# A change to a kernel

A Trainium2 kernel in raw Bass. Each change is traced through the code before it is run; then its result is given, and at the end why.

## The inputs

From the reference program:

~~~python
D_MODEL = 1024
BATCH = 1
SEQ = 256
DEPTH = 2
N_A_LAYERS = (DEPTH + 1) // 2
N_B_LAYERS = DEPTH // 2
DIFF_HEAD_DIM = 64
DIFF_V_DIM = 2 * DIFF_HEAD_DIM
DIFF_HEADS = D_MODEL // DIFF_V_DIM
MOBA_HEAD_DIM = 64
MOBA_HEADS = D_MODEL // MOBA_HEAD_DIM
MOBA_BLOCK = 256
MOBA_TOPK = 3
D_FF = 4 * D_MODEL
REL_BUCKETS = 32
REL_MAX_DIST = 128
REL_HEADS = 2 * DIFF_HEADS
Q_BLOCK = 128
DEEPNORM_ALPHA = (2 * DEPTH) ** 0.25
DEEPNORM_BETA = (8 * DEPTH) ** -0.25
LN_EPS = 1e-5
DEPTH_2 = 1
RET_HEADS = 4
RET_DK = 256
RET_DV = 256
RET_CHUNK = 128
MLA_HEADS = 8
MLA_NOPE = 128
MLA_ROPE = 64
MLA_V = 128
MLA_Q_LORA = 384
MLA_KV_LORA = 256
ATTN_BLOCK = 128
ROPE_THETA = 10000.0
N_GROUPS = 4
EXPERTS_PER_GROUP = 8
TOP_K = 2
D_EXPERT = 256
EPS = 1e-6
RET_QK_W = RET_HEADS * RET_DK
RET_V_W = RET_HEADS * RET_DV
MLA_V_W = MLA_HEADS * MLA_V
SPLITS = [RET_QK_W, RET_QK_W, RET_V_W, RET_V_W, MLA_Q_LORA, MLA_KV_LORA, MLA_ROPE, D_MODEL, D_MODEL]
IN_W = sum(SPLITS)
def setup_inputs(seed=0):
    out = dict(first_inputs(seed))
    for name, value in second_inputs(seed + 1).items():
        if name != "x":
            out[name + "_2"] = value
    return out
def setup_inputs(seed=0):
    import zlib
    import numpy as np
    out = dict(_drawn_inputs(seed))
    spreads = {}
    factors = {'lam_a': 8.0,
     'subln_a': 7.066,
     'b_ada_2': 2.784,
     'norm1_2': 6.261,
     'norm2_2': 4.839,
     'q_norm_2': 8.0,
     'kv_norm_2': 8.0,
     'b_grp_2': 6.046,
     'b_exp_2': 5.93,
     'final_norm_2': 2.834}
    for name, (base, spread) in spreads.items():
        noise = np.random.default_rng([zlib.crc32(name.encode()), seed]).standard_normal(out[name].shape)
        drawn = base * np.exp(spread * noise) if base else spread * noise
        out[name] = __import__('jax').numpy.asarray(drawn.astype(out[name].dtype))
    for name, factor in factors.items():
        out[name] = (out[name] * factor).astype(out[name].dtype)
    return out
~~~

## The kernel

This version passes the check below. Parts that the changes do not touch are left out, as marked.

~~~python
import math
from contextlib import ExitStack
import numpy as np
import concourse.bass as bass
from concourse import mybir
D = 1024
KT = D // 128
SEQ = 256
QT = SEQ // 128
D_FF = 4096
PAIRS = D_FF // 256
RING = 4
# ... lines 13 to 18 left out
EXPERTS = 32
SLOTS = 32
ROUNDS = SEQ // SLOTS
QUADS = EXPERTS // 4
CHUNKS = ROUNDS * QUADS
# ... lines 24 to 53 left out
B_RV = 111
B_RG = 115
B_GR = 119
B_GM = 123
B_RO = 127
B_MO = 131
B_WO = 135
# ... lines 61 to 80 left out
def program(nc, A):
# ... lines 82 to 84 left out
    with ctx:
        def sb(name, shape, dt=f32):
            return ctx.enter_context(nc.sbuf_tensor(name, shape, dt))
# ... lines 88 to 98 left out
        h_tm = sb("h_tm", [128, QT, D])
        with nc.sbuf_tensor("u_rows", [128, QT, D], f32) as u_rows:
# ... lines 101 to 105 left out
        q_t = sb("q_t", [128, KT, SEQ])
        o_tm = sb("o_tm", [128, QT, D])
        big = sb("big", [128, 6144])
        scr = sb("scr", [128, 2, 1536])
        mod = sb("mod", [128, 6144])
# ... lines 111 to 115 left out
        with nc.sbuf_tensor("chunk_tabs", [128, 8 + 72], i32) as chunk_tabs:
            tabs = chunk_tabs
        vec = sb("vec", [128, 128])
        modc = sb("modc", [128, 2, 8])
# ... lines 120 to 125 left out
        brow = sb("brow", [1, 64])
# ... lines 127 to 130 left out
        rstd = sb("rstd", [128, 8])
# ... lines 132 to 136 left out
        def con(name, rows=128):
            if name in LATE_AT:
                a, b = LATE_AT[name]
                if name == "mask":
                    return late_mask
                return stage[:, :, :].rearrange("p a b -> p (a b)")[:, a:b]
            a, b = CONST_AT[name]
            return consts[0:rows, a:b]
# ... lines 145 to 147 left out
        bias = big[:, 0:4096].rearrange("p (h k) -> p h k", h=16)
# ... lines 149 to 159 left out
        merged = q_t[:, :, :].rearrange("p (q a) t -> p q (a t)", q=2)
        lat = o_tm[:, :, 0:896]
        lat_t = scr[:, 1, 0:1280].rearrange("p (c t) -> p c t", c=5)
        st_ret = scr[:, 0, :].rearrange("p (h k) -> p h k", h=4)
        o_mla = mod[:, 0:2048].rearrange("p (q n) -> p q n", q=2)
        xe = k_t
        room = [0, 0]
        def carve(part, *dims):
            size = math.prod(dims)
            at = room[part]
            room[part] += size
            assert room[part] <= 1536
            names = "abc"[:len(dims)]
            piece = scr[:, part, at:at + size]
            if len(dims) == 1:
                return piece
            pattern = f"p ({' '.join(names)}) -> p {' '.join(names)}"
            return piece.rearrange(pattern, **dict(zip(names[:-1], dims[:-1])))
        sel, gsel = (carve(0, QT, 128) for _ in range(2))
        hid_e = carve(0, 256)
        silu_e = carve(0, 256)
        turned = carve(0, 512)
        y_hi, y_lo = (x_lo[:, 4 * i:4 * i + 4, :].rearrange("p (a b) t -> p a (b t)", a=2) for i in range(2))
        place_t = hid_hi[:, 0, 0, :]
        w3_slots = [stage[:, :, :].rearrange("p a b -> p (a b)"), mod[:, 0:2048], big[:, 0:2048], big[:, 2048:4096]]
        w2_slots = [big[:, 4096:6144], v_tm[:, :, :].rearrange("p a b -> p (a b)"), mod[:, 2048:4096],
                    o_tm[:, :, :].rearrange("p a b -> p (a b)")]
        upto = carve(1, QUADS, QUADS)
        steps_of = carve(1, QUADS, ROUNDS)
        limits, most, counts = (carve(1, 8) for _ in range(3))
        tabs_f = carve(1, 8 + 72)
        base_f = carve(1, 72)
        shift_f = carve(1, 72)
        passed = q_t[:, 0:3, :].rearrange("p a b -> p (a b)")[:, 0:576].rearrange("p (i s) -> p i s", s=QUADS)
        lg_groups = carve(1, QT, 4)
# ... lines 195 to 201 stand in the diff
        now = sb("now", [128, 8])
        gate_now = sb("gate_now", [128, 8])
        slot_gate = sb("slot_gate", [128, 1])
        warm = sb("warm", [128, 1])
        squares = scr[:, 0, 0:1024]
        y_f = [k_t[:, 4 * half:4 * half + 4, 128:256] for half in range(2)]
        x_pair = x_hi, x_lo
        def tiles_of_halves():
            return [(slice(4 * half, 4 * half + 4), slice(q * 128, (q + 1) * 128)) for half in range(2)
# ... lines 211 to 216 left out
        def head_banks(c):
            return pp[:, :, :] if c >= 6 else acc[:, 2 * (c % 2):2 * (c % 2) + 2, :]
        def head_bank(c, m):
            return head_banks(c)[:, m, :]
        acc = ctx.enter_context(nc.psum_tensor("acc", [128, 4, 512], f32))
        pp = ctx.enter_context(nc.psum_tensor("pp", [128, 2, 512], f32))
        tp = ctx.enter_context(nc.psum_tensor("tp", [128, 2, 512], f32))
        ret_bank = [acc[:, i, :] for i in (0, 2, 1, 3)]
        up_bank, turn_bank, y_bank = pp[:, 0, :], pp[:, 1, :], (tp[:, 0, :], tp[:, 1, :])
        def sem(name):
            return ctx.enter_context(nc.semaphore(name))
        w_full = [sem(f"w_full{i}") for i in range(RING)]
        w1_here = [sem(f"w1_here{e}") for e in range(4)]
        ada_full = [sem(f"ada_full{i}") for i in range(2)]
        S = {n: sem(n) for n in """
            w_used half_used hi_ready lo_ready xf_ready x_split xh_ready part_ready tile_ready sq_done late_in mask_in consts_in x_in relb_in vec_in lam_in onehot_in rowsg_in rowsb_in small_in badd_in
            relb_set vecrow_set bias_mm bias_copied bias_dram bias_in vec_mm vec_done
            tp_ready tp_done tp_split x_ready v_done q_done k_done sc_ready nmax_ready exp_done attw_ready o_ready o_done
            oms_done osq_ready osq_rstd o_scaled ln_stat ln_rstd ln_out h_done up_ready relu_done hid_ready hid_used
            dve_chain act_chain pool_chain lam_ready lam_exp lam_done c_silu ada_step ada_done mod_mm mod_done modc_done
# ... lines 237 to 243 stand in the diff
        block = ctx.enter_context(nc.Block())
        def w_row_tiles(w, kt, cols):
            return w[kt * 128:(kt + 2) * 128, cols].rearrange("(k p) n -> p k n", p=128)
        def w_cols(w, cols):
            return w[:, cols].rearrange("(k p) n -> p k n", p=128)
        def raw_half(b, k):
            s = ring[:, slot_of(b), :]
            if B_C <= b < B_RQK:
# ... lines 252 to 255 left out
        def is_cols(b):
# ... lines 257 to 262 left out
            return B_RQK <= b < B_RV
# ... lines 264 to 272 left out
        def _(sp):
            def load(b, src, at=0):
                n = src.shape[1] * src.shape[2]
                if b >= RING:
                    old = b - RING
                    if is_split(old):
                        sp.wait_ge(S["lo_ready"], half_index(old, 1) + 1)
                    else:
                        sp.wait_ge(S["w_used"], whole_index(old) + 1)
                dst = ring[:, slot_of(b), 0:n].rearrange("p (k n) -> p k n", k=src.shape[1])
                sp.dma_start(dst, src).then_inc(w_full[slot_of(b)], 16)
            def cols(a, n):
                return slice(a, a + n)
            sp.dma_start(consts[:, :], A["consts"]).then_inc(S["consts_in"], 16)
            sp.dma_start(h_tm[:, :, :], A["x"][0, :, :].rearrange("(q p) n -> p q n", p=128)).then_inc(S["x_in"], 16)
            for layer in range(2):
                b = B_ATT[layer]
                wv, cv = (A["w_in_a"][0, :, :], 2048) if layer == 0 else (A["w_kv_shared"], 1024)
                wq, cq = (A["w_in_a"][0, :, :], 0) if layer == 0 else (A["w_q_b"][0, :, :], 0)
                wk, ck = (A["w_in_a"][0, :, :], 1024) if layer == 0 else (A["w_kv_shared"], 0)
                wo = A["w_out_a"][0, :, :] if layer == 0 else A["w_out_b"][0, :, :]
                for i in range(4):
                    load(b + i, w_row_tiles(wv, 2 * i, cols(cv, D)))
                for i in range(4):
                    load(b + 4 + 2 * i, w_cols(wq, cols(cq + 256 * i, 256)))
                    load(b + 5 + 2 * i, w_cols(wk, cols(ck + 256 * i, 256)))
                for i in range(4):
                    load(b + 12 + i, w_row_tiles(wo, 2 * i, cols(0, D)))
                b = B_MLP[layer]
                up = A["w_up"][layer, :, :].rearrange("(k p) n -> p k n", p=128)
                down = A["w_down"][layer, :, :]
                def up_cols(j):
                    load(b + max(2 * j - 1, 0), up[:, :, 256 * j:256 * j + 256])
                def down_rows(j):
                    load(b + min(2 * j + 2, 31), down[j * 256:(j + 1) * 256, :].rearrange("(k p) n -> p k n", p=128))
                up_cols(0)
                for j in range(PAIRS):
# ... lines 310 to 312 left out
                    if layer == 1 and j == 4:
                        for x in range(2):
                            sp.dma_start(ukv[x], A["w_ukv_2"][0, 128 * x:128 * x + 128, :]).then_inc(S["ukv_in"], 16)
            w_in = A["w_in_2"][0, :, :]
            for i in range(4):
                load(B_C + i, w_row_tiles(w_in, 2 * i, cols(4096, 704)))
            def load_rqk(i):
                load(rqk_block(i), w_cols(w_in, cols(1024 * (i % 2) + 256 * (i // 2), 256)))
            load_rqk(0)
            load_rqk(1)
            for i in range(3):
                w = A["w_uq_2"][0, i * 128:(i + 1) * 128, :].rearrange("p (h c) -> p h c", c=192)
                load(B_UQ + i, w[:, :, 0:128])
                for x in range(2):
                    sp.dma_start(ring[:, slot_of(B_UQ + i), 1024 + 256 * x:1280 + 256 * x]
                                 .rearrange("p (h c) -> p h c", h=8),
# ... lines 329 to 341 stand in the diff
            def load_part(dst, src, done):
                sp.dma_start(dst.rearrange("p (k n) -> p k n", k=src.shape[1]), src).then_inc(done, 16)
            def load_w1(s, e):
                load_part(w1_slots[:, (4 if s else 0) + e, :], w1[4 * s + e, :, :, :], w1_here[e] if s else S["w1_full"])
            def load_w3(s, e):
# ... lines 347 to 360 stand in the diff
                load_w1(0, slot_of(B_WO + i))
            sp.wait_ge(S["half_used"], half_index(B_WO + 3, 1) + 1)
            load_w2(0, 1)
            for e in range(4):
# ... lines 365 to 371 stand in the diff
                done = sp.value_load(tabs[0:1, s - 1:s], min_val=1, max_val=CHUNKS)
                sp.wait_ge(S["w3_used"], done)
                for e in range(4):
                    load_w3(s, e)
                sp.wait_ge(S["w2_used"], done)
                for e in range(4):
                    load_w2(s, e)
                if s + 1 < QUADS:
                    sp.wait_ge(S["w1_moved"], 4 * s + 1)
                    for e in range(4):
                        load_w1(s + 1, e)
            for i in range(2 * QT):
                q, half = divmod(i, 2)
                cols = slice(512 * half, 512 * half + 512)
                sp.wait_ge(S["out_ready"], i + 1)
                sp.dma_start(A["out"][0, q * 128:(q + 1) * 128, cols], h_tm[:, q, cols]).then_inc(S["out_stored"], 16)
            sp.wait_ge(S["out_stored"], 32 * QT)
        @block.gpsimd
        def _(pool):
            n = [0]
            def link(ins):
                n[0] += 1
                ins.then_inc(S["pool_chain"], 1)
                pool.wait_ge(S["pool_chain"], n[0])
            pool.memset(relb[:, :], NEG).then_inc(S["relb_set"], 1)
            pool.wait_ge(S["relb_set"], 1)
            pool.dma_start(relb[0:32, :], A["rel_bias"]).then_inc(S["relb_in"], 16)
            pool.dma_start(onehot, A["onehot"]).then_inc(S["onehot_in"], 16)
            pool.memset(vec_rows[:, :], 0.0).then_inc(S["vecrow_set"], 1)
            pool.wait_ge(S["vecrow_set"], 1)
            for name, (at, rows) in VEC.items():
                flat = A[name].rearrange("a (r n) -> (a r) n", n=128)
                pool.dma_start(vec_rows[at:at + rows, :], flat).then_inc(S["vec_in"], 16)
            pool.dma_start(lam_rows, bass.AP(A["lam_a"].tensor, 0, [[0, 128], [1, 256]])).then_inc(S["lam_in"], 16)
            pool.wait_ge(S["bias_copied"], 1)
            pool.dma_start(A["bias_dram"], bias_rows.unsqueeze(1).to_broadcast([16, COPIES, 512]))\
                .then_inc(S["bias_dram"], 16)
            pool.dma_start(brow[0:1, 0:4], A["b_grp_2"]).then_inc(S["small_in"], 16)
            pool.dma_start(brow[0:1, 4:36], A["b_exp_2"]).then_inc(S["small_in"], 16)
            link(pool.memset(mod[:, :], 0.0))
            pool.dma_start(mod[0:1, :], A["b_ada_2"]).then_inc(S["badd_in"], 16)
            pool.wait_ge(S["bias_dram"], 16)
            t = A["bias_dram"].tensor
            for a in range(GROUPS):
                src = bass.AP(t, 127 + (512 - RUN) * a, [[512 - 1, RUN], [COPIES * 512, 16], [1, 256]])
                pool.dma_start(bias[RUN * a:RUN * a + RUN, :, :], src).then_inc(S["bias_in"], 16)
            def fetch(start, end):
                for i in range(start, end):
                    k, j = divmod(i, 6)
# ... lines 421 to 442 left out
            pool.wait_ge(S["r_out"], 1)
            pool.dma_start(late_mask, A["late"][:, 2048:2432]).then_inc(S["mask_in"], 16)
# ... lines 445 to 456 left out
            pool.wait_ge(S["half_used"], half_index(B_WO + 3, 1) + 1)
# ... lines 458 to 461 left out
            pool.wait_ge(S["trips_ready"], 1)
# ... lines 463 to 471 left out
        def _(pe):
# ... lines 473 to 496 left out
            def busy(count, bank=pp[:, 1, :]):
                for _ in range(count):
                    pe.matmul(bank[:, 0:CONST_COLS], ident, consts[:, :], start=True, stop=True)
# ... lines 500 to 513 left out
            def half_ready(b, k):
                pe.wait_ge(S["lo_ready"], half_index(b, k) + 1)
# ... lines 516 to 521 left out
            def tokens_out(b, freed=None, by_tile=False, before=lambda i, j: None, cuts=(0, 512, 1024)):
# ... lines 523 to 540 left out
                if by_tile:
# ... lines 542 to 546 left out
                    last.then_inc(S["tile_ready"], 1)
# ... lines 548 to 626 left out
            turned_at = {}
# ... lines 628 to 650 left out
            def attention(layer):
                b = B_ATT[layer]
                def vectors(i, j):
                    if layer == 0 and (i, j) == (3, 0):
                        pe.wait_ge(S["vec_in"], 16 * len(VEC))
                        pe.transpose(pp[:, 1, 0:128], vec_rows[:, :], ident).then_inc(S["vec_mm"], 1)
# ... lines 657 to 799 left out
            pe.matmul(pp[0:16, 0, :], relb[:, :], onehot, start=True, stop=True).then_inc(S["bias_mm"], 1)
# ... lines 801 to 823 left out
            pe.wait_ge(S["r_row0"], 1)
            tile_to_feature_major(o_tm, 0)
            def turn_second():
                pe.wait_ge(S["r_out"], 1)
# ... lines 828 to 939 left out
            for h in range(4):
                pe.wait_ge(S["st_ready"], h + 1)
# ... lines 942 to 950 left out
            def turn_y(i, k):
                if (i, k) in ((1, 1), (2, 1)):
                    pe.wait_ge(S["yret_ready"], i)
                turn_tile(o_tm, i, k)
# ... lines 955 to 959 left out
            halves_out(B_RG, x_pair, freed="y_done")
            mod_rows(0)
            halves_out(B_GR, x_pair, freed="rg_done")
            mod_rows(1)
            halves_out(B_GM, x_pair, freed="gr_done", before=turn_y)
            mod_rows(2)
            input_split()
            halves_out(B_RO, late_pair, freed="gm_done", before=lambda i, k: turn_tile(o_mla, i, k))
            mod_rows(3)
            input_split()
            halves_out(B_MO, x_pair, freed="ret_merged",
                       before=lambda i, k: turn_half(0) if (i, k) == (3, 1) else None)
            def out_part(i, k, half, q):
                kt, tok = 2 * i + k, slice(q * 128, (q + 1) * 128)
                return product(acc[:, 2 * q + half, :], (late_pair[0][:, kt, tok], late_pair[1][:, kt, tok]),
                               w_parts(B_WO + i, k, slice(512 * half, 512 * half + 512)),
                               start=(kt == 0), stop=(kt == 7))
            input_split()
            for i in range(2):
                for half in range(2):
                    if i == 0 and half == 1:
                        pe.wait_ge(S["mla_taken"], 2 * QT)
                    elif i == 1 and half == 1:
                        turn_half(1)
                    for k in range(2):
                        half_ready(B_WO + i, k)
                        for q in range(QT):
                            last = out_part(i, k, half, q)
# ... lines 988 to 1041 stand in the diff
            pe.matmul(pp[:, 0, 32:64], con("tri"), picked[:, 1, :], start=False, stop=True)
            pe.matmul(pp[:, 0, 64:96], con("ones"), picked[:, 0, :], start=True, stop=False)
            pe.matmul(pp[:, 0, 64:96], con("ones"), picked[:, 1, :], start=False, stop=True).then_inc(S["pos_ready"], 1)
            def gather(half):
                for j in range(4):
                    f = slice(512 * half + 128 * j, 512 * half + 128 * j + 128)
                    for q in range(QT):
# ... lines 1049 to 1059 stand in the diff
                for q in tiles:
                    for y in (y_hi, y_lo):
                        last = pe.matmul(acc[:, 2 * q + half, :], place_t[:, 128 * q:128 * q + 128], y[:, half, :],
                                         start=False, stop=stop and y is y_lo)
                return last
            def up(part, weight):
                for kt in range(KT):
                    for e in range(4):
                        last = pe.matmul(up_bank[32 * e:32 * e + 32, 256 * part:256 * part + 256],
                                         xe[:, kt, 32 * e:32 * e + 32], weight(e, slice(256 * kt, 256 * kt + 256)),
                                         start=(kt == 0), stop=(kt == KT - 1))
                return last
            with pe.Fori(0, chunks) as i:
                quad = pe.value_load(tabs[0:1, bass.ds(i + 8, 1)], min_val=0, max_val=QUADS - 1)
                pe.wait_ge(S["w1_full"], 64)
                pe.wait_ge(S["w1_moved"], quad * 4 + 1)
                pe.wait_ge(S["xe_done"], i * 2 + 2)
# ... lines 1077 to 1095 left out
                for half in range(2):
                    pe.wait_ge(S["xe_done"], i * 2 + 3 + half)
                    for f in range(2):
                        for e in range(4):
                            last = pe.matmul(y_bank[half][32 * e:32 * e + 32, :],
# ... lines 1101 to 1104 left out
            pe.wait_ge(S["y0_low"], chunks + 1)
            combine(0, stop=True).then_inc(S["sums_ready"], 1)
            pe.wait_ge(S["y1_low"], chunks + 1)
# ... lines 1108 to 1110 left out
        def _(act):
# ... lines 1112 to 1141 left out
            def to_input_plain(scale=None, parts=None, count=4, out=x_hi, order=halves_of_tiles()):
                at = plain[0] % 4
                for place in (order[at:at + count] if parts is None else map(quarter, parts)):
# ... lines 1145 to 1155 left out
                    last.then_inc(S["xh_ready"], 1)
# ... lines 1157 to 1165 left out
            def high_part(b, k):
# ... lines 1167 to 1172 left out
                act.activation(shaped(high_half(b, k), raw), raw, ACT.Copy).then_inc(S["hi_ready"], 1)
# ... lines 1174 to 1187 left out
            act.activation(bias_rows, pp[0:16, 0, :], ACT.Copy).then_inc(S["bias_copied"], 1)
            high(B_ATT[0] + 1)
            def exps(n, b):
                act.wait_ge(S["nmax_ready"], n + 1)
                for m in range(2):
                    for q in range(QT):
                        cols = slice(0, 128) if q == 0 else slice(128, 384)
                        last = act.activation(prob[:, b, m, cols], prob[:, b, m, cols], ACT.Exp,
                                              bias=nmax[:, b, 2 * q + m:2 * q + m + 1],
                                              accum_out=esum[:, b, 2 * q + m:2 * q + m + 1])
                last.then_inc(S["exp_done"], 1)
            def attention(layer):
                b = B_ATT[layer]
                high(b + 2, n=2)
                if layer == 0:
                    act.wait_ge(S["vec_mm"], 1)
                    act.activation(vec[:, :], pp[:, 1, 0:128], ACT.Copy).then_inc(S["vec_done"], 1)
# ... lines 1205 to 1244 left out
                scale = lam_s[:, 1:2] if layer == 0 else None
# ... lines 1246 to 1285 left out
            def norm_root(i, q):
                act.wait_ge(S["ln_stat"], QT * i + q + 1)
                act.activation(rstd[:, q:q + 1], sr[:, q:q + 1], ACT.Sqrt).then_inc(S["ln_rstd"], 1)
# ... lines 1289 to 1304 left out
            def mlp(layer):
                b = B_MLP[layer]
                for v in range(PAIRS):
# ... lines 1308 to 1311 left out
                    act.activation(relu[:, v % 2, :], pp[:, v % 2, :], ACT.Relu).then_inc(S["relu_done"], 1)
# ... lines 1313 to 1323 left out
            def mod_rows(part):
                for half in range(2):
                    at = 2048 + 1024 * part + 512 * half
                    act.wait_ge(S["mod_mm"], 2 * part + half + 2)
                    act.activation(mod[:, at:at + 512], pp[:, half, :], ACT.Copy).then_inc(S["mod_done"], 1)
# ... lines 1329 to 1335 left out
            def mixer_root(q):
                act.wait_ge(S["r_stat"], q + 1)
                act.activation(rstd[:, 2 + q:3 + q], sr[:, 2 + q:3 + q], ACT.Sqrt).then_inc(S["r_rstd"], 1)
            def mixer_input(*halves):
                to_input(lambda f: modc[:, 1, f:f + 1], lambda f: modc[:, 0, f:f + 1], halves)
            def mixer_squares(q):
                act.wait_ge(S["rows_ready"], q + 1)
# ... lines 1343 to 1346 left out
            act.wait_ge(S["r_rstd"], 1)
            act.activation(o_tm[:, 0, :], h_tm[:, 0, :], ACT.Identity, scale=rstd[:, 2:3]).then_inc(S["r_row0"], 1)
# ... lines 1349 to 1365 left out
            act.activation(rstd[:, 0:4], sr[:, 0:4], ACT.Sqrt).then_inc(S["lat_rstd"], 1)
# ... lines 1367 to 1373 left out
            for pair in range(4):
                act.wait_ge(S["uq_ready"], pair + 1)
                act.activation(qn_t[:, 2 * pair:2 * pair + 2, :].rearrange("p a b -> p (a b)"), pp[:, pair % 2, :],
                               ACT.Copy).then_inc(S["uq_done"], 1)
            act.wait_ge(S["uq_done"], 6)
            for pair in range(4):
                act.wait_ge(S["uq_ready"], 6 + pair + 1)
                act.activation(kn_t[:, 2 * pair:2 * pair + 2, :].rearrange("p a b -> p (a b)"), pp[:, pair % 2, :],
                               ACT.Copy).then_inc(S["uq_done"], 1)
# ... lines 1383 to 1408 left out
            high(B_RG + 1)
            for h in range(4):
                act.wait_ge(S["y_ready"], h + 1)
                act.activation(o_tm[:, :, 256 * h:256 * h + 256], ret_bank[h].rearrange("p (a b) -> p a b", a=2),
                               ACT.Copy).then_inc(S["y_done"], 1)
            act.wait_ge(S["hn_stat"], 1)
            act.activation(rstd[:, :], sr[:, :], ACT.Sqrt).then_inc(S["hn_rstd"], 1)
            high(B_RG + 2, n=2)
            used(B_RG + 1)
            half_out(0, rg, ACT.Silu, S["rg_done"])
            high(B_GR, n=2)
            used(B_RG + 3)
            half_out(1, rg, ACT.Silu, S["rg_done"])
            mod_rows(0)
            high(B_GR + 2, n=2)
            used(B_GR + 1)
            half_out(0, gate_r, ACT.Sigmoid, S["gr_done"])
            high(B_GM, n=2)
            used(B_GR + 3)
            half_out(1, gate_r, ACT.Sigmoid, S["gr_done"])
            mod_rows(1)
            high(B_GM + 2)
            act.wait_ge(S["sret_ready"], 4)
            to_input_plain(count=2, out=late_pair[0])
            high(B_GM + 3)
            used(B_GM + 1)
            half_out(0, gate_m, ACT.Sigmoid, S["gm_done"])
            to_input_plain(count=2, out=late_pair[0])
            high(B_RO, n=2)
            used(B_GM + 3)
            half_out(1, gate_m, ACT.Sigmoid, S["gm_done"])
            mod_rows(2)
            high(B_RO + 2)
            to_input_plain(count=2)
            high(B_RO + 3)
            to_input_plain(count=2)
            high(B_MO, n=2)
            mod_rows(3)
            high(B_MO + 2, n=2)
            used(B_RO + 3)
            to_input_plain(count=2, out=late_pair[0], order=tiles_of_halves())
            high(B_WO, n=2)
            to_input_plain(count=2, out=late_pair[0], order=tiles_of_halves())
            high(B_WO + 2, n=2)
            def router_squares(q):
                act.wait_ge(S["res_ready"], q + 1)
                act.activation(squares, h_tm[:, q, :], ACT.Square, accum_out=sv[:, 6 + q:7 + q])\
                    .then_inc(S["sq2_done"], 1)
            def router_root(q):
# ... lines 1458 to 1487 stand in the diff
                                      accum_out=group_sum[:, q:q + 1])
# ... lines 1489 to 1505 stand in the diff
                act.wait_ge(S["xe_ready"], i * 2 + 3)
                take_gathered(0)
                act.wait_ge(S["turn_ready"], i + 1)
                act.activation(turned[:, 0:256], turn_bank[:, 0:256], ACT.Copy)
                act.activation(turned[:, 256:512], turn_bank[:, 256:512], ACT.Copy,
                               accum_out=slot_gate[:, 0:1]).then_inc(S["turned_done"], 1)
                act.wait_ge(S["xe_ready"], i * 2 + 4)
                take_gathered(1)
                act.wait_ge(S["y0_scaled"], i + 1)
                act.activation(y_hi[:, 0, :].rearrange("p (a b) -> p a b", a=4), y_f[0], ACT.Copy)\
                    .then_inc(S["y0_done"], 1)
                act.wait_ge(S["y1_scaled"], i + 1)
                act.activation(y_hi[:, 1, :].rearrange("p (a b) -> p a b", a=4), y_f[1], ACT.Copy)\
                    .then_inc(S["y1_done"], 1)
            act.activation(warm[:, :], slot_gate[:, :], ACT.Sqrt)
            for q in range(QT):
                act.wait_ge(S["r_stat"], 4 + q + 1)
                act.activation(rstd[:, q:q + 1], sr[:, q:q + 1], ACT.Sqrt).then_inc(S["r_rstd"], 1)
        @block.vector
        def _(dve):
            n = [0]
            def link(ins):
                n[0] += 1
                ins.then_inc(S["dve_chain"], 1)
                dve.wait_ge(S["dve_chain"], n[0])
# ... lines 1531 to 1538 left out
            def split_plain(scale=None, parts=None, count=4, out=x_pair, order=halves_of_tiles()):
                at = plain[0] % 4
                for place in (order[at:at + count] if parts is None else map(quarter, parts)):
                    g = PLAIN[plain[0]]
                    plain[0] += 1
                    dve.wait_ge(S["xh_ready"], plain[0])
                    hi, lo = out[0][(slice(None),) + place], out[1][(slice(None),) + place]
                    src = tp[:, g % 2, :].rearrange("p (a b) -> p a b", a=hi.shape[1])
                    if scale is None:
                        last = dve.tensor_tensor(lo, src, hi, ALU.subtract)
                    else:
                        last = dve.scalar_tensor_tensor(lo, src, scale, hi, ALU.mult, ALU.subtract)
                    last.then_inc(S["tp_split"], 1)
            def split_part():
                n = inputs[0]
                g, (q, half) = input_groups[n], divmod(n % 4, 2)
# ... lines 1555 to 1609 left out
            def attention(layer):
# ... lines 1611 to 1655 left out
                if layer == 0:
# ... lines 1657 to 1659 left out
                    dve.tensor_reduce(lam_s[:, 0:2], lam_t[:, :, :], AX.X, ALU.add).then_inc(S["lam_ready"], 1)
# ... lines 1661 to 1682 left out
                scale = lam_s[:, 1:2] if layer == 0 else None
# ... lines 1684 to 1818 left out
            def last_norm(q):
# ... lines 1820 to 1822 left out
                dve.scalar_tensor_tensor(h_tm[:, q, :], o_tm[:, q, :], rstd[:, q:q + 1], rows_b,
                                         ALU.mult, ALU.add).then_inc(S["rows_ready"], 1)
# ... lines 1825 to 1830 left out
            def mixer_stat(q):
# ... lines 1832 to 1834 left out
                dve.reciprocal(sr[:, 2 + q:3 + q], sv[:, at]).then_inc(S["r_stat"], 1)
# ... lines 1836 to 1849 left out
            dve.wait_ge(S["r_rstd"], 2)
            dve.tensor_scalar(o_tm[:, 1, :], h_tm[:, 1, :], rstd[:, 3:4], None, ALU.mult).then_inc(S["r_out"], 1)
            split_input(3)
            low(B_C + 1, n=5)
            def rotate(out1, out2, bank, cos, sin, done, count, tmp):
# ... lines 1855 to 1860 left out
                dve.tensor_tensor(out2, a[:, 1, :], b[:, 0, :], ALU.add).then_inc(done, 1)
# ... lines 1862 to 1941 left out
            for h in range(4):
# ... lines 1943 to 1945 left out
                dve.tensor_tensor(st_ret[:, h, 256:384], ret_bank[h][:, 256:384], decay[:, 0:128], ALU.mult)\
                    .then_inc(S["st_ready"], 1)
# ... lines 1948 to 1966 left out
            low(B_RG + 2, n=4)
            dve.wait_ge(S["rg_done"], 4)
            for q in range(QT):
                dve.tensor_tensor(o_tm[:, q, :], o_tm[:, q, :], rg[:, q, :], ALU.mult).then_inc(S["yret_ready"], 1)
            low(B_GR + 2, n=5)
            dve.wait_ge(S["y_ready"], 4)
            split_plain(count=2, out=late_pair)
            low(B_GM + 3)
            split_plain(count=2, out=late_pair)
            low(B_RO, n=3)
            split_plain(count=2)
            def merge_ret(half):
                used(B_RO + 2 * half + 1)
                dve.wait_ge(S["gr_done"], 4)
                cols = slice(512 * half, 512 * half + 512)
                for q in range(QT):
                    dve.tensor_tensor(merged[:, q, cols], acc[:, 2 * q + half, :], gate_r[:, q, cols], ALU.mult)\
                        .then_inc(S["ret_merged"], 1)
            def merge_mla(half):
                used(B_MO + 2 * half + 1)
                dve.wait_ge(S["gm_done"], 4)
                dve.wait_ge(S["ret_merged"], 4)
                cols = slice(512 * half, 512 * half + 512)
                for q in range(QT):
                    dve.tensor_tensor(gate_m[:, q, cols], acc[:, 2 * q + half, :], gate_m[:, q, cols], ALU.mult)\
                        .then_inc(S["mla_taken"], 1)
                for q in range(QT):
                    dve.wait_ge(S["mla_taken"], QT * half + q + 1)
                    dve.tensor_tensor(merged[:, q, cols], merged[:, q, cols], gate_m[:, q, cols], ALU.add)\
                        .then_inc(S["mla_merged"], 1)
            merge_ret(0)
            low(B_RO + 3)
            split_plain(count=2)
            low(B_MO)
            merge_ret(1)
            low(B_MO + 1)
            dve.wait_ge(S["mod_done"], 8)
            dve.wait_ge(S["rowsg_in"], 80)
            link(dve.scalar_tensor_tensor(mod[:, 4096:5120], mod[:, 4096:5120], 1.0, rows_g, ALU.add, ALU.mult))
            low(B_MO + 2)
            merge_mla(0)
            low(B_MO + 3)
            split_plain(count=2, out=late_pair, order=tiles_of_halves())
            low(B_WO)
            merge_mla(1)
            low(B_WO + 1)
            split_plain(count=2, out=late_pair, order=tiles_of_halves())
            low(B_WO + 2, n=2)
            def residual(q):
# ... lines 2016 to 2023 stand in the diff
                link(dve.tensor_scalar(sv[:, at], sv[:, at], 1.0 / D, EPS, ALU.mult, ALU.add))
# ... lines 2025 to 2047 stand in the diff
                return t.unsqueeze(2).to_broadcast([128, QT, 4])
            order8 = con("order").unsqueeze(1).to_broadcast([128, 8, 8])
            order4 = con("order")[:, 0:4].unsqueeze(1).to_broadcast([128, QT, 4])
            dve.tensor_reduce(group_top, lg_groups, AX.X, ALU.max)
            link(dve.tensor_reduce(best1, lg_experts, AX.X, ALU.max))
            dve.tensor_tensor(group_ordered, lg_groups, of_tiles(group_top), ALU.is_equal)
            link(dve.tensor_tensor(ordered, lg_experts, of_groups(best1), ALU.is_equal))
            dve.tensor_scalar(group_top, group_top, -1.0, None, ALU.mult).then_inc(S["lg_max"], 1)
            dve.tensor_tensor(group_ordered, group_ordered, order4, ALU.mult)
# ... lines 2057 to 2061 left out
            link(dve.scalar_tensor_tensor(rest, first_at, NEG, lg_experts, ALU.mult, ALU.add))
            link(dve.tensor_reduce(best2, rest, AX.X, ALU.max))
            dve.tensor_tensor(gap, best2, best1, ALU.subtract).then_inc(S["lg_m2"], 1)
# ... lines 2065 to 2068 left out
            link(dve.tensor_tensor(rest, first_at, second_at, ALU.add))
            of_expert = "p q (g e) -> p (q g) e"
            chosen = group_one.rearrange("p q g -> p (q g)")
            dve.tensor_tensor(picked.rearrange(of_expert, e=8), rest, of_groups(chosen), ALU.mult)\
                .then_inc(S["mask_ready"], 1)
            dve.wait_ge(S["pos_ready"], 1)
            pos = pp[:, 0, 0:64].rearrange("p (q e) -> p q e", q=2)
            iota = con("iota")
# ... lines 2077 to 2084 left out
            link(dve.scalar_tensor_tensor(of_tile(now), pos[:, :, 0:4], 1.0, picked[:, :, 0:4], ALU.add, ALU.mult))
            select()
            dve.scalar_tensor_tensor(posn, pos, 1.0, picked, ALU.add, ALU.mult)
            totals = pp[:, 0, 64:96].rearrange("p (s e) -> p s e", e=4)
            link(dve.tensor_reduce(most, totals, AX.X, ALU.max))
            link(dve.scalar_tensor_tensor(steps_of, most.unsqueeze(2).to_broadcast([128, QUADS, ROUNDS]), 1.0,
                                          limits.unsqueeze(1).to_broadcast([128, QUADS, ROUNDS]), ALU.max, ALU.is_gt))
            link(dve.tensor_reduce(counts, steps_of, AX.X, ALU.add))
            link(dve.tensor_tensor(steps_of, upto, counts.unsqueeze(1).to_broadcast([128, QUADS, QUADS]), ALU.mult))
            ends, quad_f = tabs_f[:, 0:8], tabs_f[:, 8:80]
            link(dve.tensor_reduce(ends, steps_of, AX.X, ALU.add))
            every_end = ends.unsqueeze(1).to_broadcast([128, 72, QUADS])
# ... lines 2097 to 2099 left out
            dve.tensor_copy(tabs[:, :], tabs_f).then_inc(S["trips_ready"], 1)
# ... lines 2101 to 2104 left out
            dve.wait_ge(S["lg_e2"], 1)
            dve.wait_ge(S["lg_exp"], 1)
# ... lines 2107 to 2116 left out
            dve.wait_ge(S["trips_ready"], 1)
            chunks = dve.value_load(tabs[0:1, 7:8], min_val=QUADS, max_val=CHUNKS)
# ... lines 2119 to 2157 left out
            def final_stats(q):
# ... lines 2159 to 2163 left out
                dve.reciprocal(sr[:, q:q + 1], sv[:, q:q + 1]).then_inc(S["r_stat"], 1)
            def final_rows(q):
                dve.wait_ge(S["r_rstd"], 4 + q + 1)
# ... lines 2167 to 2225 left out
~~~

## The check

Each version is built for the chip and then run in the instruction-level simulator with its race detector on. The run must end, and the outputs must be finite and agree with the reference within bounds. A version can fail by a data race, a semaphore race, a deadlock, NaN or inf, wrong values, a read of memory that it has not written, or a refusal by the build. The simulator fills memory that was never written with NaN and refuses most reads of bytes that still belong to an earlier tile.

## Change 1, to the kernel above

~~~diff
--- before.py
+++ after.py
@@ -195,7 +195,6 @@
         lg_experts, first_at, second_at, ordered, rest = (carve(1, 8, 8) for _ in range(5))
         best1, top_at, best2, gap, ratio, first_gate, second_gate = (carve(1, 8) for _ in range(7))
         group_ordered, group_one, group_exp = (carve(1, QT, 4) for _ in range(3))
-        lg_shift = carve(1, 36)
         group_top, group_at, group_sum = (carve(1, QT) for _ in range(3))
         gates, picked, posn = (carve(1, QT, EXPERTS) for _ in range(3))
         w_rt = carve(1, KT, 36)
@@ -237,7 +236,7 @@
             lat_copied lat_stat lat_rstd lat_done rq_done rk_done uqr_in ukv_in ukv_used kpe_done uq_ready uq_done pe_done vmla_done
             rv_done sret_ready st_ready y_ready y_done hn_stat hn_rstd rg_done gr_done yret_ready ret_merged gm_done
             mla_taken mla_merged wo_done out_stored out_ready
-            r_stat r_rstd rows_ready r_row0 r_out res_ready m_ready sq2_done u_done cols_mm cols_done crow_mm crow_done lg_ready lg_copied lg_max lg_exp lg_m2 lg_e2 mask_ready pos_ready trips_ready
+            r_stat r_rstd rows_ready r_row0 r_out res_ready sq2_done u_ready u_done lg_ready lg_copied lg_max lg_exp lg_m2 lg_e2 mask_ready pos_ready trips_ready
             sel_ready gsel_ready xe_ready xe_done w1_full w1_moved w1_used w3_used w2_used w3_full w2_full silu_done hid_done turn_ready turned_done y0_ready y0_scaled y1_scaled y0_done y1_done y0_low y1_low
             sums_ready final_chain
             """.split()}
@@ -329,13 +328,6 @@
                                  w[:, :, 128 + 32 * x:160 + 32 * x]).then_inc(S["uqr_in"], 16)
             for i in range(2, 8):
                 load_rqk(i)
-            for b, w, c in ((B_RV, w_in, 2048), (B_RG, w_in, 3072), (B_GR, w_in, 4800), (B_GM, w_in, 5824),
-                            (B_RO, A["w_ret_o_2"][0, :, :], 0), (B_MO, A["w_mla_o_2"][0, :, :], 0)):
-                for i in range(4):
-                    half, k = divmod(i, 2)
-                    load(b + i, w[512 * k:512 * k + 512, cols(c + 512 * half, 512)].rearrange("(k p) n -> p k n", p=128))
-            for i in range(4):
-                load(B_WO + i, w_row_tiles(A["w_out_2"][0, :, :], 2 * i, cols(0, D)))
             w1 = A["w1_2"][0, :, :, :, :].rearrange("g e (p k) f -> (g e) p k f", p=128)
             w3 = A["w3_2"][0, :, :, :, :].rearrange("g e (p k) f -> (g e) p k f", p=128)
             w2 = A["w2_2"][0, :, :, :, :].rearrange("g e (p k) n -> (g e) p k n", p=128)
@@ -347,14 +339,26 @@
                 load_part(w3_slots[e], w3[4 * s + e, :, :, :], S["w3_full"])
             def load_w2(s, e):
                 load_part(w2_slots[e], w2[4 * s + e, :, :, :], S["w2_full"])
-            sp.wait_ge(S["st_ready"], 4)
-            load_w3(0, 0)
-            sp.wait_ge(S["xh_ready"], 20)
-            load_w3(0, 1)
-            sp.wait_ge(S["yret_ready"], QT)
-            load_w3(0, 2)
+            for b, w, c in ((B_RV, w_in, 2048), (B_RG, w_in, 3072), (B_GR, w_in, 4800), (B_GM, w_in, 5824),
+                            (B_RO, A["w_ret_o_2"][0, :, :], 0), (B_MO, A["w_mla_o_2"][0, :, :], 0)):
+                for i in range(4):
+                    half, k = divmod(i, 2)
+                    load(b + i, w[512 * k:512 * k + 512, cols(c + 512 * half, 512)].rearrange("(k p) n -> p k n", p=128))
+                    if b + i == B_GR + 1:
+                        sp.wait_ge(S["st_ready"], 4)
+                        load_w3(0, 0)
+                    elif b + i == B_RO + 2:
+                        sp.wait_ge(S["yret_ready"], QT)
+                        load_w3(0, 2)
+                    elif b + i == B_MO + 1:
+                        sp.wait_ge(S["xh_ready"], 20)
+                        load_w3(0, 1)
+            for i in range(4):
+                load(B_WO + i, w_row_tiles(A["w_out_2"][0, :, :], 2 * i, cols(0, D)))
+                if i == 1:
+                    sp.wait_ge(S["ret_merged"], 2 * QT)
+                    load_w3(0, 3)
             sp.wait_ge(S["mla_merged"], 2 * QT)
-            load_w3(0, 3)
             load_w2(0, 0)
             for i in range(4):
                 sp.wait_ge(S["lo_ready"], half_index(B_WO + i, 1) + 1)
@@ -365,7 +369,6 @@
                 load_w1(1, e)
             sp.wait_ge(S["u_done"], QT)
             load_w2(0, 3)
-            sp.wait_ge(S["cols_done"], 2)
             load_w2(0, 2)
             sp.wait_ge(S["trips_ready"], 1)
             for s in range(1, QUADS):
@@ -988,54 +991,41 @@
                         if half == 1:
                             last.then_inc(S["half_used"], 1)
             input_split()
-            for q in range(QT):
+            for i in range(2, 4):
+                for k in range(2):
+                    half_ready(B_WO + i, k)
+                    for half in range(2):
+                        last = out_part(i, k, half, 0)
+            last.then_inc(S["tile_ready"], 1)
+            for half in range(2):
                 for i in range(2, 4):
                     for k in range(2):
-                        half_ready(B_WO + i, k)
-                        for half in range(2):
-                            last = out_part(i, k, half, q)
-                        if q == 1:
+                        last = out_part(i, k, half, 1)
+                        if half == 1:
                             last.then_inc(S["half_used"], 1)
-                if q == 0:
+                if half == 0:
                     last.then_inc(S["tile_ready"], 1)
             pe.wait_ge(S["small_in"], 64)
             pe.wait_ge(S["mod_done"], 8)
             def turn_rows(q):
-                pe.wait_ge(S["m_ready"], q + 1)
+                pe.wait_ge(S["u_ready"], q + 1)
                 tile_to_feature_major(o_tm, q)
                 return groups[0]
-            def logits(q, turned_at, between=lambda: None):
+            def logits(q, turned_at):
                 for kt in range(KT):
                     if kt % 4 == 0:
                         emptied(turned_at - 2 + kt // 4)
-                    if kt == 4:
-                        between()
-                    last = pe.matmul(pp[:, q, 0:36], q_t[:, kt, q * 128:(q + 1) * 128], w_rt[:, kt, :],
-                                     start=(kt == 0), stop=(kt == KT - 1))
-                return last
-            def shift_columns(out, shift):
-                for k in range(KT):
-                    last = pe.matmul(out[:, k:k + 1], shift[:, k, :], con("ones", 1)[:, 0:1], start=True, stop=True)
-                last.then_inc(S["cols_mm"], 1)
-            tile0 = turn_rows(0)
-            shift_columns(acc[:, 0, 0:8], mod[0:1, 3072:4096].rearrange("a (k j) -> a k j", k=KT))
-            logits(0, tile0)
-            tile1 = turn_rows(1)
-            pe.wait_ge(S["cols_done"], 1)
-            for k in range(KT):
-                pe.matmul(acc[0:1, 1, 0:36], modc[:, 0, k:k + 1], w_rt[:, k, :], start=(k == 0), stop=False)
-            pe.matmul(acc[0:1, 1, 0:36], con("ones", 1)[:, 0:1], brow[0:1, 0:36], start=False, stop=True)\
-                .then_inc(S["crow_mm"], 1)
-            def every_row():
-                pe.wait_ge(S["crow_done"], 1)
-                pe.matmul(pp[:, 0, 64:100], con("ones", 1), brow[0:1, 0:36], start=True, stop=True)\
-                    .then_inc(S["crow_mm"], 1)
-            logits(1, tile1, every_row).then_inc(S["lg_ready"], 1)
-            shift_columns(tp[:, 1, 0:8], mod[0:1, 3072:4096].rearrange("a (j k) -> a k j", k=KT))
-            for q in range(QT):
+                    pe.matmul(pp[:, q, 0:36], q_t[:, kt, q * 128:(q + 1) * 128], w_rt[:, kt, :],
+                              start=(kt == 0), stop=False)
+                return pe.matmul(pp[:, q, 0:36], con("ones", 1), brow[0:1, 0:36], start=False, stop=True)
+            def residual_in(q):
                 for half in range(2):
                     pe.matmul(acc[:, 2 * q + half, :], ident, h_tm[:, q, 512 * half:512 * half + 512],
                               start=True, stop=False)
+            for q in range(QT):
+                last = logits(q, turn_rows(q))
+            last.then_inc(S["lg_ready"], 1)
+            residual_in(0)
             pe.wait_ge(S["mask_ready"], 1)
             pe.matmul(pp[:, 0, 0:32], con("tri"), picked[:, 0, :], start=True, stop=True)
             pe.matmul(pp[:, 0, 32:64], con("ones"), picked[:, 0, :], start=True, stop=False)
@@ -1049,11 +1039,11 @@
                         last = pe.matmul(y_bank[half][:, 128 * j:128 * j + 128], u_tm[:, q, f], sel[:, q, :],
                                          start=(q == 0), stop=(q == 1))
                 last.then_inc(S["xe_ready"], 1)
-            busy(1, tp[:, 0, :])
-            pe.wait_ge(S["cols_done"], 2)
+            pe.wait_ge(S["u_done"], QT)
             pe.wait_ge(S["sel_ready"], 1)
             gather(0)
             gather(1)
+            residual_in(1)
             pe.wait_ge(S["trips_ready"], 1)
             chunks = pe.value_load(tabs[0:1, 7:8], min_val=QUADS, max_val=CHUNKS)
             def combine(half, stop=False, tiles=range(QT)):
@@ -1458,30 +1448,21 @@
                 act.wait_ge(S["r_stat"], 2 + q + 1)
                 act.activation(rstd[:, q:q + 1], sr[:, q:q + 1], ACT.Sqrt).then_inc(S["r_rstd"], 1)
             def router_rows(q):
-                act.wait_ge(S["m_ready"], q + 1)
-                act.wait_ge(S["r_rstd"], 2 + q + 1)
+                act.wait_ge(S["u_ready"], q + 1)
                 act.activation(u_tm[:, q, :].rearrange("p (k j) -> p j k", k=KT),
-                               o_tm[:, q, :].rearrange("p (j k) -> p j k", k=KT), ACT.Identity,
-                               scale=rstd[:, q:q + 1]).then_inc(S["u_done"], 1)
+                               o_tm[:, q, :].rearrange("p (j k) -> p j k", k=KT), ACT.Copy).then_inc(S["u_done"], 1)
             def router_turned(q):
                 for half in range(2):
                     copied([q_t[:, 4 * half:4 * half + 4, q * 128:(q + 1) * 128]])
+            act.activation(warm[:, :], rstd[:, 0:1], ACT.Sqrt)
             router_squares(0)
             router_root(0)
+            router_turned(0)
             router_rows(0)
-            router_turned(0)
-            act.wait_ge(S["cols_mm"], 1)
-            act.activation(modc[:, 0, :], acc[:, 0, 0:8], ACT.Copy).then_inc(S["cols_done"], 1)
             router_squares(1)
+            router_root(1)
             router_turned(1)
-            act.wait_ge(S["crow_mm"], 1)
-            act.activation(brow[0:1, 0:36], acc[0:1, 1, 0:36], ACT.Copy).then_inc(S["crow_done"], 1)
-            router_root(1)
-            act.wait_ge(S["crow_mm"], 2)
-            act.activation(lg_shift, pp[:, 0, 64:100], ACT.Copy).then_inc(S["crow_done"], 1)
             router_rows(1)
-            act.wait_ge(S["cols_mm"], 2)
-            act.activation(modc[:, 1, :], tp[:, 1, 0:8], ACT.Copy).then_inc(S["cols_done"], 1)
             act.wait_ge(S["lg_max"], 1)
             for q in range(QT):
                 last = act.activation(group_exp[:, q, :], lg_groups[:, q, :], ACT.Exp, bias=group_top[:, q:q + 1],
@@ -1489,17 +1470,14 @@
             last.then_inc(S["lg_exp"], 1)
             act.wait_ge(S["lg_m2"], 1)
             act.activation(ratio, gap, ACT.Exp).then_inc(S["lg_e2"], 1)
-            act.wait_ge(S["trips_ready"], 1)
-            chunks = act.value_load(tabs[0:1, 7:8], min_val=QUADS, max_val=CHUNKS)
             def take_gathered(half):
-                for j in range(4):
-                    kt = 4 * half + j
-                    last = act.activation(xe[:, kt, 0:128], y_bank[half][:, 128 * j:128 * j + 128], ACT.Identity,
-                                          bias=modc[:, 1, kt:kt + 1])
-                last.then_inc(S["xe_done"], 1)
+                act.activation(xe[:, 4 * half:4 * half + 4, 0:128], y_bank[half].rearrange("p (a b) -> p a b", a=4),
+                               ACT.Copy).then_inc(S["xe_done"], 1)
             for half in range(2):
                 act.wait_ge(S["xe_ready"], half + 1)
                 take_gathered(half)
+            act.wait_ge(S["trips_ready"], 1)
+            chunks = act.value_load(tabs[0:1, 7:8], min_val=QUADS, max_val=CHUNKS)
             with act.Fori(0, chunks) as i:
                 act.wait_ge(S["w3_used"], i + 1)
                 act.activation(silu_e, up_bank[:, 0:256], ACT.Silu).then_inc(S["silu_done"], 1)
@@ -2016,8 +1994,18 @@
                 bank = acc[:, 2 * q:2 * q + 2, :].rearrange("p a b -> p (a b)")
                 link(dve.tensor_tensor(o_tm[:, q, :], bank, mod[:, 2048:3072], ALU.mult))
                 dve.tensor_tensor(h_tm[:, q, :], h_tm[:, q, :], o_tm[:, q, :], ALU.add).then_inc(S["res_ready"], 1)
+            def residual_half(q, half):
+                cols = slice(512 * half, 512 * half + 512)
+                link(dve.tensor_tensor(o_tm[:, q, cols], acc[:, 2 * q + half, :],
+                                       mod[:, 2048 + 512 * half:2560 + 512 * half], ALU.mult))
+                return dve.tensor_tensor(h_tm[:, q, cols], h_tm[:, q, cols], o_tm[:, q, cols], ALU.add)
+            def scale(q):
                 dve.wait_ge(S["res_ready"], q + 1)
-                dve.tensor_tensor(o_tm[:, q, :], h_tm[:, q, :], mod[:, 4096:5120], ALU.mult).then_inc(S["m_ready"], 1)
+                link(dve.tensor_tensor(o_tm[:, q, :], h_tm[:, q, :], mod[:, 4096:5120], ALU.mult))
+            def shift(q):
+                dve.wait_ge(S["r_rstd"], 2 + q + 1)
+                dve.scalar_tensor_tensor(o_tm[:, q, :], o_tm[:, q, :], rstd[:, q:q + 1], mod[:, 3072:4096],
+                                         ALU.mult, ALU.add).then_inc(S["u_ready"], 1)
             def router_stat(q):
                 at = slice(6 + q, 7 + q)
                 dve.wait_ge(S["sq2_done"], q + 1)
@@ -2025,23 +2013,24 @@
                 dve.reciprocal(sr[:, q:q + 1], sv[:, at]).then_inc(S["r_stat"], 1)
             dve.wait_ge(S["tile_ready"], 1)
             residual(0)
+            scale(0)
             quads, rounds = (con("iota")[:, 0:n] for n in (QUADS, ROUNDS))
             link(dve.tensor_scalar(limits, rounds, float(SLOTS), None, ALU.mult))
             link(dve.tensor_tensor(upto, quads.unsqueeze(2).to_broadcast([128, QUADS, QUADS]),
                                    quads.unsqueeze(1).to_broadcast([128, QUADS, QUADS]), ALU.is_ge))
             router_stat(0)
+            dve.wait_ge(S["tile_ready"], 2)
+            link(residual_half(1, 0))
+            shift(0)
             used(B_WO + 3)
-            residual(1)
+            residual_half(1, 1).then_inc(S["res_ready"], 1)
+            scale(1)
             router_stat(1)
+            shift(1)
             dve.wait_ge(S["lg_ready"], 1)
-            dve.wait_ge(S["r_rstd"], 2 + QT)
-            dve.wait_ge(S["crow_done"], 2)
             for q in range(QT):
-                dve.scalar_tensor_tensor(lg_groups[:, q, :], pp[:, q, 0:4], rstd[:, q:q + 1], lg_shift[:, 0:4],
-                                         ALU.mult, ALU.add)
-                last = dve.scalar_tensor_tensor(lg_experts[:, 4 * q:4 * q + 4, :].rearrange("p g e -> p (g e)"),
-                                                pp[:, q, 4:36], rstd[:, q:q + 1], lg_shift[:, 4:36], ALU.mult, ALU.add)
-            link(last)
+                dve.tensor_copy(lg_groups[:, q, :], pp[:, q, 0:4])
+            link(dve.tensor_copy(lg_experts[:, :, :].rearrange("p (q g) e -> p q (g e)", q=QT), pp[:, :, 4:36]))
             def of_groups(t):
                 return t.unsqueeze(2).to_broadcast([128, 8, 8])
             def of_tiles(t):
~~~

### Trace

1. Hunks in order.
 (a) `lg_shift` goes, so later `carve(1, ...)` pieces move down 36 columns.
 (b) Semaphores `m_ready`, `cols_*` and `crow_*` go; `u_ready` comes.
 (c) On SP, `load_w3(0, 0..3)` moves in among the ring loads, and w3 slot 3 now waits `ret_merged` instead of `mla_merged`.
 (d) The `cols_done` wait before `load_w2(0, 2)` goes.
 (e) On PE, the output projection is reordered with a second `tile_ready`, the logits take the bias row, the shift matmuls go, and `residual_in` is split around the gather.
 (f) On ACT, a warm-up Sqrt is added, turning precedes `router_rows`, and xe is copied without bias before the `trips_ready` wait.
 (g) On DVE, `residual_half`, `scale` and `shift` come in, and logits are plainly copied.

2. Carve. Part 1 adds 64+64+24+80+72+72+8+320+56+24 = 784. Then 6 and 192 give 982, and `w_rt` takes 288, ending at 1270; it previously spanned 1018 to 1306. Does `w_rt` at 982 meet new tenants? `lat_t` spans 0:1280 and already overlapped the old place, so the load already needed to follow it. This closes as far as the printed aliases go.

3. SP deadlock. Could an inserted wait need a later ring block?
 - After block 120 (`B_GR + 1`), SP waits `st_ready` 4. DVE makes these before `low(B_RG + 2, n=4)`, so from blocks before the gates.
 - After 129 (`B_RO + 2`), SP waits `yret_ready` 2. Loading 129 already waited for the low half of 125, which is in `low(B_GR + 2, n=5)`, behind `yret_ready`.
 - After 132 (`B_MO + 1`), SP waits `xh_ready` 20. ACT's printed plain counts are y 2+2, o_mla 2+2, merged 2+2. If 12 came earlier, 20 is the end of o_mla, after `high(B_RO + 3)`, block 130, already loaded. The earlier 12 are left out; x and two attention outputs at four groups each would fit. Slot 1 is `mod[:, 0:2048]`, which is o_mla, so that is the fitting meaning.
 - After 136 (`B_WO + 1`), SP waits `ret_merged` 4. Its load already waited for `low(B_MO + 1)`, which follows `merge_ret(1)`.
 No cycle appears.

4. SP overwrites. The old loads also sat behind `low(B_MO + 3)`; does losing that order expose a reader? Slot 0 is `stage`, guarded by `st_ready` 4 as its last printed table use (`decay`). Slot 2, `big[:, 0:2048]`, is guarded by the product with `rg`. Slot 3, `big[:, 2048:4096]`, is right only if `gate_r` lives there. The definitions of `rg`, `gate_r` and `gate_m` are left out. The `yret_ready` guard on the first third and the retained `mla_merged` guard on `big[:, 4096:6144]` fit rg, gate_r, gate_m in that order. `merge_ret` reads gate_r and increments `ret_merged`, so nothing printed contradicts it. A residue of doubt stays here and on `stage`.

5. Output projection. Tile 0 runs i=2,3, k=0,1, both halves, then `tile_ready` 1. Then q=1 half 0 runs kt 4..7, `tile_ready` 2, then half 1 with four `half_used` increments in the order B_WO+2 k0, k1, B_WO+3 k0, k1. Each comes after every read of its half. Does `tile_ready` start at 0, since `tokens_out` can also increment it? The unchanged wait for 1 guards the acc reads in passing code, which needs a zero start. DVE then reads bank 2 while PE writes bank 3: different banks, so the Trainium skill's PSUM collision rule is not touched. `used(B_WO + 3)` covers bank 3.

6. DVE and ACT loop, q=0. `residual(0)` gives `res_ready` 1; `scale(0)` waits for it and is linked. ACT squares gives `sq2_done` 1, DVE `r_stat` 3, ACT `r_rstd` 3. DVE waits `tile_ready` 2, does half 0 of tile 1 linked, then `shift(0)` waits `r_rstd` 3 and gives `u_ready` 1. PE transposes o_tm tile 0, ACT turns it and then copies u. For q=1: half 1, `res_ready` 2, scale, `sq2_done` 2, `r_stat` 4, `r_rstd` 4, `u_ready` 2. ACT order squares, root, turned, rows matches; no one waits ahead of its producer.

7. Same-engine hazards. `scale` writes o_tm after the add that reads it, held by `res_ready`; `shift` reads a linked product. Is half 0 of tile 1 covered by `res_ready` 2? It was linked. The warm Sqrt reads `rstd[:, 0:1]`, written by ACT at `hn_rstd`. Order returns to ACT through later results that depend on it, and all eight columns were written.

8. Who writes `mod[:, 3072:4096]` on all partitions? `mod_rows(1)` copies `pp[:, half, :]` on 128 partitions; DVE has waited `mod_done` 8. The neighbouring slices for gate and scale are used on all rows too, by the same route. The values are the shift the old column form used from row 0.

9. `load_w2(0, 2)` overwrites `mod[:, 2048:4096]` after `u_done` 2. That follows `u_ready` 2, thus `shift(1)` and both residual reads. `load_w2(0, 3)` overwrites o_tm: PE's transposes of tile 1 are done before `router_turned(1)`, which ACT runs before `router_rows(1)`. Ordered.

10. Logits. `pp[:, q, 0:36]` starts at kt=0, runs eight products, then ones[1,128] times `brow[0:1, 0:36]` with stop. brow keeps its raw bias under `small_in` 64. Banks 0 and 1 are distinct groups. The result, u·W + b, equals the former rstd·(m·W) + (shift·W + b). DVE copies groups per tile and experts as [128, 2, 32] from both banks; the destination view has g=4, e=8, also 32. VectorE may read PSUM. `lg_ready` comes from the last matmul.

11. Gather. PE waits `u_done` 2, and `emptied` inside logits(1) freed both tp banks. xe receives u with shift already in; an empty slot is zero instead of shift, and its gate is zero. `take_gathered` gives `xe_done` 1 and 2; the loop still asks i*2+2. Moving it before `trips_ready` writes k_t after `xe_ready`, itself behind `sel_ready`.

12. `residual_in`. acc banks 0,1 begin before the mask and 2,3 after the gather. DVE's reads of all four precede `u_ready` 2. With the crow and column matmuls gone, no printed matmul between there and `combine` clears a bit in acc. By the Trainium skill a `first_mm` clears only its own bank's bits, so pp and tp starts leave the sums alone.

13. Weighing. No certain fault was found on any schedule. The riskiest new access is the early DMA into `big[:, 2048:4096]`, closed by `sp.wait_ge(S["ret_merged"], 2 * QT)` if gate_r lies there; next is the earlier `stage` overwrite behind `st_ready`. A data race there would be the likeliest failure. The forecast is a pass.

Verdict before the run: it passes the check (chance of passing: 84 in 100).

### Result

The version passed the check.

## Why change 1 passed

A near version failed with a data race:

~~~text
RaceCondition: Single-core race (core 0)
READ(u_rows) without proper synchronization with prior op WRITE(u_rows) which is Activation instruction #635, but this READ is only synchronized with Activation instructions through #634.
Prior Instruction I-8272 : ACT Activation wait:S[u_ready]>=2 out=[dt.float32@u_rows_set+1024:[[2048, 128], [1, 128], [128, 8]]] in=[dt.float32@o_tm_set+1024:[[2048, 128], [1, 1024]], 0, 1, 0] func=ActivationFunctionType.Copy  update:S[u_done]++1
[cut]
~~~

From that version to this one:

~~~diff
--- before.py
+++ after.py
@@ -1040,4 +1040,5 @@
                                          start=(q == 0), stop=(q == 1))
                 last.then_inc(S["xe_ready"], 1)
+            pe.wait_ge(S["u_done"], QT)
             pe.wait_ge(S["sel_ready"], 1)
             gather(0)
~~~

The weakest place is the PE gather, which uses `u_tm[:, q, f]` as an operand. For tile 1, ACT writes that buffer in `router_rows(1)`, and its increment of `u_done` is that write's own completion signal.

ACT runs `router_turned(1)` before `router_rows(1)`, as it did before the change. The `tp` bank release that PE takes inside `logits` therefore likely reaches only the instruction before the copy. `lg_ready`, `mask_ready` and `sel_ready` follow from the logits through DVE, and no printed DVE line there waits on `u_done`. The body of `select` is left out.

`pe.wait_ge(S["u_done"], QT)` closes the gap. The near version differs only by lacking it. Its message names the writer as Activation #635, a Copy into `u_rows_set+1024` from `o_tm_set+1024` with update `S[u_done]++1`, and says the read is synchronized only through #634. The reading instruction is not named; it is likely the gather's matmul.

Before the change, `pe.wait_ge(S["cols_done"], 2)` covered this, because ACT made that second increment after `router_rows(1)`. The change removes that wait and puts the `u_done` wait in its place.

Rule, from the message: a read must be synchronized with the completion of the write itself, and an earlier instruction of the same engine is not enough.

On a chip. No chip run of this version is shown, and a pass in the simulator leaves that open.

The trace in hindsight. The trace forecast a pass, which is the result. Step 11 holds the deciding line, "PE waits `u_done` 2", but goes straight on to the `tp` banks. It does not ask whether `sel_ready` or the turned banks would cover the copy, nor name `cols_done` as the old guard. Step 13 calls the load into `big[:, 2048:4096]` the riskiest access instead.

Recounted: 784, 982 and 1270 columns, blocks 120, 129, 132 and 136, and `r_rstd` 3 and 4 all hold.

Steps 3 (twelve earlier `xh_ready` counts), 4 (places of `gate_r` and the last `stage` reader), 5 (`tile_ready` starting at 0) and 7 (the `rstd` order) rest on left-out lines. The pass settles those doubts for the simulator only.

To carry over. When a change removes a wait that also covered another buffer, and that buffer's write comes after the instruction whose signal the reader still takes, check that the reader waits, directly or through another engine, on a semaphore incremented by that write or, for a compute write, by a later compute instruction of its engine.
